# A change to a kernel

A Trainium2 kernel in raw Bass. Each change is traced through the code before it is run; then its result is given, and at the end why.

## The inputs

From the reference program:

~~~python
D_MODEL = 1024
BATCH = 1
SEQ = 512
DEPTH = 2
DEC_BATCH = 8
DEC_SEQ = 8
PAST_LEN = 1024
PAGE_SIZE = 128
HEAD_DIM = 64
GLA_HEADS = D_MODEL // 256
GLA_DV = 64
GLA_DK = 32
GLA_RANK = 16
GLA_TAU = 16.0
HGRN_HEADS = D_MODEL // 256
HGRN_DK = 64
HGRN_DV = 64
ATT_HEADS = D_MODEL // 128
DILATED_GROUPS = ((128, 1), (512, 4), (2048, 16))
WINDOW_MAX = 2048
ROT_DIM = HEAD_DIM // 4
ROPE_THETA = 500000.0
CHUNK = 64
D_FF = 2816
N_EXPERTS = 8
TOP_K = 2
D_FF_EXPERT = 1408
EPS = 1e-6
MIX_WIDTH = GLA_HEADS * GLA_DV + HGRN_HEADS * HGRN_DV + ATT_HEADS * HEAD_DIM
IN_SPLITS = (
    GLA_HEADS * GLA_DK,
    GLA_HEADS * GLA_DK,
    GLA_HEADS * GLA_DV,
    GLA_RANK,
    GLA_HEADS * GLA_DV,
    HGRN_HEADS * HGRN_DK,
    HGRN_HEADS * HGRN_DK,
    HGRN_HEADS * HGRN_DV,
    HGRN_HEADS * HGRN_DV,
    ATT_HEADS * HEAD_DIM,
    ATT_HEADS * HEAD_DIM,
    ATT_HEADS * HEAD_DIM,
)
N_IN = sum(IN_SPLITS)
N_DENSE = (DEPTH + 1) // 2
N_MOE = DEPTH // 2
~~~

The reference program's inputs, by name, type and shape:

~~~text
x_prompt: float32 [1, 512, 1024]
x_sample: float32 [8, 8, 1024]
state_gla: float32 [2, 8, 4, 32, 64]
state_hgrn: float32 [2, 8, 4, 64, 64]
cache_k_win: float32 [2, 8, 1024, 8, 64]
cache_v_win: float32 [2, 8, 1024, 8, 64]
norm_mix_g: float32 [2, 1024]
w_in: float32 [2, 1024, 3344]
gla_w_gate_up: float32 [2, 16, 128]
gla_b_gate: float32 [2, 128]
gla_norm_g: float32 [2, 64]
hgrn_lb_logits: float32 [2, 256]
hgrn_norm_g: float32 [2, 64]
attn_q_norm_g: float32 [2, 64]
attn_k_norm_g: float32 [2, 64]
w_out: float32 [2, 1024, 1024]
norm_ffn_g: float32 [2, 1024]
ffn_w_gate: float32 [1, 1024, 2816]
ffn_w_up: float32 [1, 1024, 2816]
ffn_w_down: float32 [1, 2816, 1024]
moe_w_router: float32 [1, 1024, 8]
moe_w_gate: float32 [1, 8, 1024, 1408]
moe_w_up: float32 [1, 8, 1024, 1408]
moe_w_down: float32 [1, 8, 1408, 1024]
~~~

## The kernel

This version passes the check below. Parts that the changes do not touch are left out, as marked.

~~~python
from contextlib import ExitStack
import numpy as np
import concourse.bass as bass
from concourse import mybir
F32 = mybir.dt.float32
F32R = mybir.dt.float32r
U32 = mybir.dt.uint32
ALU = mybir.AluOpType
ACT = mybir.ActivationFunctionType
AX = mybir.AxisListType
P = 128
D_MODEL, SEQ, DEPTH, NB, DEC, PAST = 1024, 512, 2, 8, 8, 1024
# ... lines 13 to 91 left out
CT = 3
# ... lines 93 to 169 left out
def build(nc, d):
    ctx = ExitStack()
    with ctx:
# ... lines 173 to 259 left out
        S = H[:, 4:8, :].rearrange("p a t -> p (a t)")[:, 0:CT * 4 * DV].rearrange("p (c k v) -> p c k v", c=CT, k=4)
# ... lines 261 to 320 left out
        ps = ctx.enter_context(nc.psum_tensor("ps", [P, 8, 512], F32))
# ... lines 322 to 343 left out
        dch, ach = sem("dve_chain"), sem("act_chain")
# ... lines 345 to 349 left out
        kdt_ps, kdt_ready, a_ready, as_ready = (sem(n) for n in ("kdt_ps", "kdt_ready", "a_ready", "as_ready"))
# ... lines 351 to 392 left out
        for L in range(DEPTH):
# ... lines 394 to 417 left out
        for L in range(DEPTH):
# ... lines 419 to 1143 left out
        def _(pe):
# ... lines 1145 to 1160 left out
            def idle_products(n, bank, col=0):
                for _ in range(n):
                    nc.tensor.matmul(ps[:, bank, col:col + P], const["ones"], const["ones"], start=True, stop=True, skip_group_check=True)
# ... lines 1164 to 1169 left out
            for L in range(DEPTH):
# ... lines 1171 to 1173 left out
                idle_products(18, 7)
# ... lines 1175 to 1223 left out
                ring_n += NV
                def late_values(n, ks):
                    if LATE_TILE[n] < TT:
                        parts = [(ps[:, LATE_BANK[n], :], LATE_TILE[n] * P, 0)]
                    else:
                        parts = [(ps[NS * h:NS * h + NS, LATE_BANK[n], 0:256], SEQ, 256 * h) for h in range(2)]
                    for k in ks:
                        for out, t, c in parts:
                            w = out.shape[-1]
                            op = nc.tensor.matmul(out, X[:, k, t:t + out.shape[0]], late_w[k // 2][:, k % 2 * 512 + c:k % 2 * 512 + c + w],
                                                  start=k == 0, stop=k == KC - 1, skip_group_check=True)
                    if KC - 1 in ks:
                        op.then_inc(v_half, 1)
                def turn_kd(ct, L=L):
                    pe.wait_ge(term_ready, L * CT * NI + ct * NI + ITEM_AT[("kd", 0)] + 1)
                    for c in range(TT):
                        nc.tensor.transpose(ps[:, 1, c * P:c * P + P], kd[:, c * P:c * P + P], const["ident"])
                    o = (ct > 0) * P
                    if ct:
                        pe.wait_ge(osq_ready, 4 * L + (0, 1, 3)[ct])
                    nc.tensor.transpose(ps[0:NS, KDS_BANK[ct], o:o + P], kd[:, SEQ:T], const["ident"]).then_inc(kdt_ps, 1)
                pe.wait_ge(dve_job, (L + 1) * DVE_N[-1])
                pe.wait_ge(act_job, L * ACT_N[-1] + ACT_N[NJ - 2])
                late_values(0, range(KC))
                pe.wait_ge(act_job, (L + 1) * ACT_N[-1])
                late_values(1, range(KC))
                turn_kd(0)
                pe.wait_ge(v_ready, N_VAL * L + TT + 1 + 1)
                late_values(2, range(KC))
                for ct in range(CT):
                    nh = CT_HEADS[ct]
                    it0 = L * CT * NI + ct * NI
                    n_a = 8 * L + (0, 4, 6)[ct]
                    heads = [(h, chunk_rows(h, nh), ((0, 4, 6)[ct] + h) * DV) for h in range(nh)]
                    def off_blocks(n):
                        i, c = 1 + n // TT, n % TT
                        pe.wait_ge(term_ready, it0 + ITEM_AT[("kt", i)] + 1)
                        w = nh * BLK
                        m = P if i * BLK > P // 2 else P // 2
                        o = i * w + c * NBLK * w
                        return nc.tensor.matmul(ps[0:m, 4 + o // 512, o % 512:o % 512 + w], Kt[:, i - 1, c, 0:m], Qbd[i - 1][:, c * w:c * w + w],
                                                start=True, stop=True)
                    n_off = TT * (NBLK - 1)
                    if ct == 0:
                        for n in range(n_off):
                            op = off_blocks(n)
                            if n == n_off - 1:
                                op.then_inc(off_done, 1)
                    pe.wait_ge(kdt_ready, CT * L + ct + 1)
                    if ct:
                        idle_products(10, 1, NS)
                    pe.wait_ge(term_ready, it0 + ITEM_AT[("sj", 0)] + 1)
                    sj = Pr[:, 0, 0:SEQ].rearrange("p (b s t) -> p b s t", b=NB, s=DEC)
                    for j in range(DEC):
                        op = nc.tensor.matmul(ps[:, 1, 0:NS].rearrange("p (b t) -> p b t", b=NB), const["to_row"][:, BLK - 1 - j:BLK - 1 - j + P],
                                              sj[:, :, j, :], start=j == 0, stop=j == DEC - 1)
                    op.then_inc(prod_used, 1)
                    if ct:
                        idle_products(4, 1, NS)
                        pe.wait_ge(orinv_ready, 4 * L + (2, 3)[ct - 1])
                        if ct == 1:
                            late_values(3, range(KC))
                        else:
                            idle_products(10, 1, NS)
                        pe.wait_ge(mixl_ready, 4 * L + (2, 3)[ct - 1])
                        for n in range(n_off):
                            op = off_blocks(n)
                        op.then_inc(off_done, 1)
                    else:
                        pe.wait_ge(v_ready, N_VAL * L + TT + 1 + 3)
                    for j in range(SUB):
                        pe.wait_ge(term_ready, it0 + ITEM_AT[("pj", j)] + 1)
                        w = SUB - j
                        pj = Pr[:, (j + 1) % 2, 0:SEQ // SUB * w].rearrange("p (n q s) -> p n q s", q=BLK // SUB, s=w)
                        for q in range(BLK // SUB):
                            row = q * SUB + j
                            op = nc.tensor.matmul(ps[:, 0, :].rearrange("p (n s) -> p n s", s=BLK)[:, :, row:row + w],
                                                  const["to_row"][:, BLK - 1 - row:BLK - 1 - row + P], pj[:, :, q, :],
                                                  start=row == 0, stop=j == SUB - 1, skip_group_check=True)
                        op.then_inc(prod_used, 1)
# ... lines 1304 to 1310 stand in the diff
                        pe.wait_ge(sn_ready, CT * L + ct)
                    for h, r, vo in heads:
                        op = nc.tensor.matmul(ATS[ct][h], const["of_row8"][r], E_rows[r, SEQ:T], start=True, stop=True)
                    op.then_inc(ats_done, 1)
                    for h, r, vo in heads:
                        nc.tensor.matmul(ps[:, AT_BANK[ct][h], :], const["of_row16"][r], E_rows[r, 0:SEQ], start=True, stop=False, skip_group_check=True)
                    q8 = Q8[L].rearrange("p (n s) -> p n s", s=8)
                    q4 = Q4[L].rearrange("p (n b s) -> p n b s", b=2, s=4)
                    for keys, queries, a, e in ((K8[L], q8, 8, 16), (K4[L][0], q4[:, :, 0, :], 4, 8), (K4[L][1], q4[:, :, 1, :], 12, 16)):
                        for c in range(TT):
                            for h, r, vo in heads:
                                out = ps[:, AT_BANK[ct][h], c * P:c * P + P].rearrange("p (n s) -> p n s", s=BLK)[:, :, a:e]
                                op = nc.tensor.matmul(out, keys[r, c * P:c * P + P], queries[r, c * NBLK:(c + 1) * NBLK, :],
                                                      start=False, stop=True, skip_group_check=True)
# ... lines 1325 to 1330 stand in the diff
                            op = nc.tensor.matmul(ps[r, 1, c * DV:c * DV + DV], KdT[:, c, r], V[:, c, vo:vo + DV],
                                                  start=True, stop=True)
                    op.then_inc(upd_done, 1)
                    def state_products(some):
                        for h, r, vo in some:
                            pe.wait_ge(vbd_ready, 8 * L + vo // DV + 1)
                            nc.tensor.matmul(ps[r, 2, :], KdT[0:NS, TT, r], vbds[vo // DV % 2][0:NS, :], start=True, stop=True).then_inc(vbd_used, 1)
                    if nh == 4:
                        pe.wait_ge(a_ready, n_a + 2)
                    elif ct == 1:
                        late_values(4, range(SUB, KC))
                    else:
                        pe.wait_ge(as_ready, CT * L + ct + 1)
                        idle_products(6, 2)
                    if ct:
                        pe.wait_ge(as_ready, CT * L + ct + 1)
                    state_products(heads[:2])
                    if nh == 4:
                        pe.wait_ge(a_ready, n_a + 3)
                        idle_products(6, 3)
                        pe.wait_ge(s0_in[0], 16 * (L + 1))
                        pe.wait_ge(s0_in[1], 16 * (L + 1))
                    pe.wait_ge(a_ready, n_a + nh)
                    for k in range(nh // 2):
                        bp, bs = 3 + 2 * k, 4 + 2 * k
                        both = [(*heads[2 * k + hb], slice(hb * DV, hb * DV + DV)) for hb in range(2)]
                        for c in range(TT):
                            t = slice(c * P, c * P + P)
                            for h, r, vo, o in both:
                                nc.tensor.matmul(ps[o, bp, t], V[:, c, vo:vo + DV], A[:, h, t], start=c == 0, stop=c == 0, skip_group_check=True)
                        pe.wait_ge(as_ready, CT * L + ct + 1)
                        for h, r, vo, o in both:
                            nc.tensor.matmul(ps[o, bs, 0:NS], V[:, TT, vo:vo + DV], A[:, h, SEQ:T],
                                             start=True, stop=False, skip_group_check=True)
                        pe.wait_ge(s_ready, CT * L + ct + 1)
                        for c in range(1, TT):
                            t = slice(c * P, c * P + P)
                            for h, r, vo, o in both:
                                nc.tensor.matmul(ps[o, bp, t], S[r, ct, c - 1, :], Qe[r, ct, t], start=False, stop=True, skip_group_check=True)
                        for b in range(NB):
                            t = DEC * b
                            for h, r, vo, o in both:
                                op = nc.tensor.matmul(ps[o, bs, t:t + DEC], S0[r, ct, b, :], Qe[r, ct, SEQ + t:SEQ + t + DEC],
                                                      start=False, stop=True, skip_group_check=True)
                        op.then_inc(o_done, 1)
                        if 2 * k + 2 < nh:
                            state_products(heads[2:])
                    if ct + 1 < CT:
                        turn_kd(ct + 1)
                    if ct == 1:
                        pe.wait_ge(v_ready, N_VAL * (L + 1))
                    for k in range(nh // 2):
                        osq = norm_at[ct][k][0]
                        pe.wait_ge(osq_ready, 4 * L + (0, 2, 3)[ct] + k + 1)
                        nc.tensor.matmul(ps[:, OSS_BANK[k], :], const["bones"], osq, start=True, stop=True)
                    for k in range(nh // 2):
                        osq_s = norm_at[ct][k][2]
                        nc.tensor.matmul(ps[:, 6, (k + 1) * NS:(k + 2) * NS], const["bones"], osq_s, start=True, stop=True).then_inc(oss_done, 1)
                pe.wait_ge(mixl_ready, 4 * (L + 1))
                pe.wait_ge(sn_ready, CT * (L + 1))
                n0 = N_STEP * L
                def prompt_scores(n):
                    if 0 <= n < N_STEP:
                        hp, i = n // TT, n % TT
                        w = P * (i + 1)
                        if n >= 1:
                            pe.wait_ge(mx_ready, n0 + n)
                        for c in range(0, w, 256):
                            e = min(c + 256, w)
                            for h in range(2):
                                r = slice(h * DH, h * DH + DH)
                                op = nc.tensor.matmul(ps[:, h, c:e], QK[r, hp, i * P:i * P + P], QK[r, 4 + hp, c:e],
                                                      start=True, stop=True)
                        op.then_inc(sc_done, 1)
                def prompt_turn(n):
                    if 0 <= n < N_STEP:
                        i = n % TT
                        pe.wait_ge(pn_ready, n0 + n + 1)
                        if n >= 1:
                            pe.wait_ge(pt_ready, n0 + n)
# ... lines 1411 to 1473 left out
                for c in range(NB + 2):
                    if c == 0:
                        prompt_scores(0)
                        idle_products(3, 7)
                        prompt_scores(1)
                        new_key_scores()
                        idle_products(6, 7)
                    if c < NB:
                        sample_scores(c)
                    if c == 0:
                        idle_products(24, 7)
# ... lines 1485 to 1542 left out
                idle_products(18, 7)
# ... lines 1544 to 1594 left out
            nc.tensor.matmul(ps[:, 6, o:o + 40], const["before"], M, start=True, stop=True, skip_group_check=True)
# ... lines 1596 to 1706 left out
        def _(dve):
# ... lines 1708 to 1741 left out
            for L in range(DEPTH):
# ... lines 1743 to 1887 left out
                for ct in range(CT):
# ... lines 1889 to 1896 left out
                    op.then_inc(as_ready, 1)
# ... lines 1898 to 2217 left out
    for L in range(DEPTH):
# ... lines 2219 to 2242 left out
    for L in range(DEPTH):
# ... lines 2244 to 2281 left out
~~~

## The check

Each version is built for the chip and then run in the instruction-level simulator with its race detector on. The run must end, and the outputs must be finite and agree with the reference within bounds. A version can fail by a data race, a semaphore race, a deadlock, NaN or inf, wrong values, a read of memory that it has not written, or a refusal by the build. The simulator fills memory that was never written with NaN and refuses most reads of bytes that still belong to an earlier tile.

## Change 1, to the kernel above

~~~diff
--- before.py
+++ after.py
@@ -1304,7 +1304,7 @@
                         if ct == 1:
                             late_values(4, (j,))
                         else:
-                            idle_products(3, 3)
+                            idle_products(9 if ct == 0 else 3, 3)
                     pe.wait_ge(e_ready, CT * L + ct + 1)
                     if ct:
                         pe.wait_ge(v_ready, N_VAL * L + TT + 1 + 4)
@@ -1325,6 +1325,8 @@
                                 if e - a == 4 and a == 12 and c == TT - 1:
                                     op.then_inc(at_done, 1)
                     if nh == 4:
+                        pe.wait_ge(as_ready, CT * L + ct + 1)
+                        idle_products(16, 7)
                         pe.wait_ge(a_ready, n_a + 1)
                     for c in range(TT):
                         for h, r, vo in heads:
~~~

### Trace

1. Hunk 1, in the block after each `pj` group: for `ct == 0` the filler count goes from 3 to 9, on bank 3, columns 0:128. `ct == 2` keeps 3 and `ct == 1` keeps `late_values(4, (j,))`. Hunk 2, under `if nh == 4:`: adds `pe.wait_ge(as_ready, CT * L + ct + 1)` and `idle_products(16, 7)`, which writes `ps[:, 7, 0:128]`. No semaphore increment is added or removed.

2. Operands. `idle_products` issues `nc.tensor.matmul(ps[:, bank, col:col + P], const["ones"], const["ones"], start=True, stop=True, ...)`. Output is 128 fp32 columns, 512 bytes of a 2 KiB bank. The same call with bank 7 already runs at the layer head (`idle_products(18, 7)`), so `ones` is written before this point.

3. Bank 3 in hunk 1. For ct = 0 and each j, three products to the same columns at the same place become nine. The enclosing waits are `term_ready` for `pj` j and nothing between the third and fourth product. Does a reader of bank 3 appear in the gap? The first new product of j = 0 directly follows an old one on the same queue, and the last one of j = 3 precedes `e_ready`. Any reader ordered after a later PE increment stays ordered after these too, since the Trainium skill's TensorE page says matmuls complete in program order. Any reader of earlier data had to be finished before the old products. Bank 3 is next written by an AT or output product with `start=True`. Nothing new is exposed.

4. The `as_ready` wait: values. L=0, ct=0 gives 1; L=1 gives 4. DVE issues `op.then_inc(as_ready, 1)` once per ct, CT = 3 per layer, so 1 and 4 are the ct = 0 increments. The same value is already awaited later in ct = 0, before the `bs` products. The wait only moves earlier.

5. Can the earlier wait deadlock? Between the new and old places PE does `upd_done`, `vbd_used` twice, and waits on `a_ready` +1 to +4. The cycle needs DVE to wait for one of those before `as_ready`. The inputs of the sample scores come from `ats_done`, incremented before the wait, and `at_done` is also already issued. The increment stands only nine lines inside DVE's `for ct in range(CT)` at 1888; lines 1889 to 1896 are left out. Nothing printed places an `upd_done` or `vbd_used` wait there. No cycle is shown.

6. Bank 7: who holds data there at ct = 0? `off_blocks` has w = 4*16 = 64, o = 64i + 512c, so bank 4 + c. For c = 3, i = 1 it is bank 7, columns 64:128; for i = 7 columns 448:512. The filler covers 0:128, thus the i = 1 block. `start=True` also clears the written bits of the bank, but the off blocks are single start/stop products and no accumulation follows on them.

7. Are those off blocks read by then? They are finished at `off_done`, before the `pj` groups. Their reader is left out. VectorE may take only one tensor from PSUM, per the skill's PSUM page, so the off blocks and the AT banks cannot be combined in one instruction from two PSUM inputs; the off blocks can be moved to A separately and before AT. Whether that read precedes `e_ready` or `as_ready` is not printed.

8. Does an AT bank or ATS lie in bank 7? The `a_ready` steps read: n_a+1 before bank 1 is written, n_a+2 before bank 2, n_a+3 before bank 3. Heads 0, 1 and 2 therefore fit banks 1, 2 and 3; head 3 is in another bank, and `AT_BANK` is left out. If it were 7, the filler would overwrite it before `a_ready` n_a+4. Bank 0 is free after `e_ready`, so it fits as well. `ATS[0]` in bank 7 would be closed exactly by the new `as_ready` wait; the existing ct = 2 code pairs `as_ready` with a filler on bank 2 in the same way.

9. Later users of bank 7, such as `late_values(3, ...)` and `OSS_BANK`, are later on the same PE queue and open with `start`. The preceding late tile is covered by the `v_ready ... + 1 + 3` wait at ct = 0. A wrong order toward a later reader does not arise, because that reader waits on a later PE increment.

10. Weighing: hunk 1 is closed by queue order. The wait value in hunk 2 is right and reachable on the printed lines. The riskiest access is the filler into bank 7, over off block c = 3, i = 1, with head 3's AT bank unprinted; the line that would close it is `pe.wait_ge(as_ready, CT * L + ct + 1)` together with the earlier `e_ready` wait. If it does not, a data race on bank 7 comes first. The forecast leans to a pass.

Verdict before the run: it passes the check (chance of passing: 64 in 100).

### Result

The version failed with a data race.

~~~text
PsumBankConflict: PSUM bank conflict (core 0): DVE READ(ps) and the earlier PE WRITE(ps) both use PSUM bank 7, partitions 0-31, and nothing orders them: the earlier instruction is PE instruction #1274 and engine DVE is only synchronized with PE instructions through #1258.
Prior Instruction I-5088 :  PE Matmult out=[dt.float32@ps_set+3584:[[4096, 128], [1, 128]]] in=[dt.float32@constants_set:[[4985, 128], [1, 128]], dt.float32@constants_set:[[4985, 128], [1, 128]]] start_tensor_calc=True stop_tensor_calc=True tile_size=(128, 128) tile_position=(0, 0) 
Current Instruction I-14992 : DVE TensorTensor wait:S[dve_chain]>=32 out=[dt.float32@scratch_set+8208:[[12736, 64], [128, 4], [1, 112]]] in=[dt.float32@scratch_set+8208:[[12736, 64], [128, 4], [1, 112]], dt.float32@ps_set+2112:[[4096, 64], [512, 4], [64, 7], [1, 16]]] op=AluOpType.add 
~~~

## Trying a fix

The PE write at element 3584 = 7 * 512 is a filler of `idle_products(16, 7)`. The DVE add reads from 2112 = 4 * 512 + 64, four banks by seven blocks of 16 columns: head 0's off blocks in banks 4 to 7. DVE is synchronized through #1258, head 0's last AT product, so none of the sixteen fillers is ordered before its read. Steps 7 and 10 left that reader open. `as_ready` does not cover it; the added bank 7 call is the fault. The conflict is per bank, so columns 0:64 would not help. Banks 4 to 7 are being read, and banks 0 to 3 likely hold the AT products. A repair needs a bank already released: after `a_ready` at `n_a + 1` the existing update products overwrite bank 1, so the fillers fit there.

~~~diff
--- before.py
+++ after.py
@@ -1327,6 +1327,6 @@
                     if nh == 4:
                         pe.wait_ge(as_ready, CT * L + ct + 1)
-                        idle_products(16, 7)
                         pe.wait_ge(a_ready, n_a + 1)
+                        idle_products(16, 1)
                     for c in range(TT):
                         for h, r, vo in heads:
~~~

The fillers now write bank 1, columns 0:128, behind the wait that already guards the update products over columns 0:256 of all partitions. Those products follow on the same queue with `start=True` and replace the ones. The earlier `as_ready` wait stays; in the failing run PE had passed it in layer 0. No count changes. The remaining risk is a later fault hidden by this one, such as hunk 1's fillers in bank 3, which only extend existing writes. Chance of passing: 93 in 100.

The patched version passed the check.

The run confirms that bank 1 is free for the sixteen fillers behind `a_ready`, `n_a + 1`, and that the earlier `as_ready` wait does not deadlock; the patched version was not run on a chip. The patch cures the fault and adds no wait. It gives up the fillers' place before `a_ready`: PE now issues them only after head 0 is released.

## Why change 1 failed

The rule is in the Trainium skill's PSUM page: accesses of two engines to one bank and quadrant must be ordered, whichever columns they touch. Before the change, the waits on `a_ready` protected these lines: PE wrote nothing after the AT products until `n_a + 1`, then bank 1, bank 2 only after `n_a + 2` and bank 3 only after `n_a + 3`, and it waited for `n_a + nh` before it wrote bank 4. On a chip (not run) the failing version's accesses may collide with error 1004, or the products may overwrite unread off blocks.

The trace in hindsight. Step 6 found the overlap in bank 7, columns 64:128, and step 7 asked the right question, but step 10 closed it with `as_ready` "together with the earlier `e_ready` wait", though no line ties either to the off blocks' reader. `as_ready` precedes the use of `A[:, h, SEQ:T]`, the sample part. Off blocks belong to the prompt part `A[:, h, t]`, which `a_ready` guards. The products for heads 0 and 1 are held until `a_ready, n_a + nh`, all four heads, just before the output products write banks 3 and 4; that pointed to reads of the off banks continuing until then.

Step 7's idea that the off blocks may be read before AT did not help, since the DVE read came after the AT products. Step 9's claim that a later reader waits on a later PE increment does not hold for this reader: by the message it was synchronized with PE only through #1258, which comes before the fillers. Step 8 spent its doubt on `AT_BANK`, which the message does not involve. The patched version keeps the nine products of step 3 and the earlier wait of steps 4 and 5, and it passed: the cycle that step 5 looked for did not arise.

To carry over. When filler matmuls are put into a PSUM bank that still holds results, and the reader of those results does not wait on a later PE increment, find the semaphore that reports the last read of those results. A wait that reports another part of the same computation does not release the bank when its increment comes before the last read.
